# A change to a kernel

A Trainium2 kernel in Tile. Each change is traced through the code before it is run; then its result is given, and at the end why.

## The inputs

From the reference program:

~~~python
D_MODEL = 1024
BATCH = 1
SEQ = 256
DEPTH = 2
D_MIX = D_MODEL
HEAD_DIM = 64
N_FOX_HEADS = 4
N_GMLP_GROUPS = 4
N_NSA_HEADS = 4
N_NSA_KV = 1
N_POOL_GROUPS = 4
W_FOX = N_FOX_HEADS * HEAD_DIM
W_GMLP = N_GMLP_GROUPS * HEAD_DIM
W_NSA = N_NSA_HEADS * HEAD_DIM
W_POOL = N_POOL_GROUPS * HEAD_DIM
W_NSA_KV = N_NSA_KV * HEAD_DIM
IN_SPLITS = (W_FOX, W_FOX, W_FOX, N_FOX_HEADS, W_GMLP, W_GMLP, W_NSA, W_NSA_KV, W_NSA_KV, W_NSA_KV, W_NSA_KV, W_NSA_KV, W_NSA_KV, 3 * N_NSA_HEADS, W_POOL)
N_IN = 3 * W_FOX + N_FOX_HEADS + 2 * W_GMLP + W_NSA + 6 * W_NSA_KV + 3 * N_NSA_HEADS + W_POOL
D_FF = 2816
ROPE_THETA = 500000.0
ROPE_DIM = HEAD_DIM // 4
Q_BLOCK = 128
NSA_Q_BLOCK = 64
GMLP_CHUNK = 128
CMP_LEN = 32
CMP_STRIDE = 16
CMP_HIDDEN = 256
SEL_LEN = 64
SEL_TOP = 16
WINDOW = 512
POOL_SIZES = (2, 4, 8, 16)
FFN_RES_WEIGHT = 0.5
EPS = 1e-6
NEG_INF = -1e30
SEL_FORCE = 1e3
kernel_name = 'hybrid_fox_gmlp_nsa_pool_macaron'
F32 = jnp.float32
~~~

The reference program's inputs, by name, type and shape:

~~~text
x: float32 [1, 256, 1024]
ffn1_norm: float32 [2, 1024]
ffn1_w1: float32 [2, 1024, 2816]
ffn1_w3: float32 [2, 1024, 2816]
ffn1_w2: float32 [2, 2816, 1024]
mix_norm: float32 [2, 1024]
w_in: float32 [2, 1024, 2192]
w_out: float32 [2, 1024, 1024]
fox_f_bias: float32 [2, 4]
fox_q_norm: float32 [2, 64]
fox_k_norm: float32 [2, 64]
gmlp_v_norm: float32 [2, 256]
gmlp_w_s: float32 [2, 4, 128, 128]
gmlp_b_s: float32 [2, 4, 128]
nsa_q_norm: float32 [2, 64]
nsa_kc_norm: float32 [2, 64]
nsa_ks_norm: float32 [2, 64]
nsa_kw_norm: float32 [2, 64]
nsa_cmp_pos_k: float32 [2, 32, 64]
nsa_cmp_k_w1: float32 [2, 2048, 256]
nsa_cmp_k_w2: float32 [2, 256, 64]
nsa_cmp_pos_v: float32 [2, 32, 64]
nsa_cmp_v_w1: float32 [2, 2048, 256]
nsa_cmp_v_w2: float32 [2, 256, 64]
nsa_gate_bias: float32 [2, 12]
pool_w: float32 [2, 4, 64, 64]
pool_scale: float32 [2, 256]
ffn2_norm: float32 [2, 1024]
ffn2_w1: float32 [2, 1024, 2816]
ffn2_w3: float32 [2, 1024, 2816]
ffn2_w2: float32 [2, 2816, 1024]
~~~

## The kernel

This version passes the check below. Parts that the changes do not touch are left out, as marked.

~~~python
from types import SimpleNamespace
import numpy as np
import concourse.bass as bass
import concourse.tile as tile
from concourse import mybir
from concourse._compat import with_exitstack
F32 = mybir.dt.float32
F32R = mybir.dt.float32r
AF = mybir.ActivationFunctionType
ALU = mybir.AluOpType
AX = mybir.AxisListType
PSUM = bass.MemoryType.PSUM
L = 2
T = 256
D = 1024
DFF = 2816
NM = DFF // 128
EPS = 1e-6
NEG = -1e30
NC = 15
NTILES = 35
_COLS = {}
_o = 0
for _n, _w in (("fq", 256), ("fk", 256), ("fv", 256), ("ff", 4), ("gu", 256), ("gv", 256), ("nq", 256),
               ("kc", 64), ("vc", 64), ("ks", 64), ("vs", 64), ("kw", 64), ("vw", 64), ("ng", 12), ("pz", 256)):
    _COLS[_n] = (_o, _w)
    _o += _w
NIN = _o
_GROUPS = {"A": ("kc", "vc", "gv"), "B": ("nq", "ks", "kw"), "D": ("fv", "vs", "vw", "ff", "ng"), "C": ("fq", "fk")}
_GW = {g: sum(_COLS[n][1] for n in ns) for g, ns in _GROUPS.items()}
_KORD = (2, 3, 6, 7, 4, 5, 0, 1)
def _offsets(items):
    at, o = {}, 0
    for n, w in items:
        at[n] = (o, w)
        o += w
    return at, o
_PAR, _NPAR = _offsets((("mix_g", 8), ("ffn2_g", 8), ("fgq", 1), ("fgk", 1), ("ngain", 384),
                        ("gvn", 256), ("bs", 256), ("bias16", 16), ("pos", 32), ("pscale", 2), ("kcn", 64),
                        ("cw2", 256), ("wsT", 512), ("pw", 256)))
_CON, _NCON = _offsets((("mask", 256),
                        ("rope", 64), ("crope", 32), ("cmask", 32), ("crow", 2), ("eighth", 14),
                        ("band", 1088), ("stack", 16)))
@with_exitstack
def tile_macaron(ctx, tc, xT, g0, const0, consts, params, w13, w2, wA, wB, wD, wC, wE, wcmp, wo, out):
    nc = tc.nc
    def pool(name, bufs, **kw):
        return ctx.enter_context(tc.tile_pool(name=name, bufs=bufs, **kw))
# ... lines 49 to 52 left out
    at = pool("at", 6)
    w1p = pool("w1p", 1)
    tiles = pool("tiles", NTILES)
    banks = pool("banks", 8, space=PSUM)
    def bank_a():
        a = banks.tile([128, 512], F32, name="a", tag="bank")
        return a
    def bank_h():
        h = banks.tile([128, 512], F32, name="h", tag="bank")
        return h
    def s2():
        s = tiles.tile([128, 512], F32, name="s", tag="tile")
        return s
    def halves(s):
        return s.rearrange("p (a n) -> p a n", a=2)
    def split(src, n, cuts=2, loads=1):
        h = spl.tile([128, 2048], F32R)
        lo = spl.tile([128, 2048], F32R)
        r = raws.tile([128, 2048], F32)
        def part(a, b):
            nc.sync.dma_start(r[:, a:b], src[:, a:b])
            for i in range(a, b, n // cuts):
                c = slice(i, min(i + n // cuts, b))
                nc.scalar.activation(h[:, c], r[:, c], AF.Copy)
                nc.vector.tensor_tensor(lo[:, c], r[:, c], h[:, c].bitcast(F32), op=ALU.subtract)
        for i in range(loads):
            part(n * i // loads, n * (i + 1) // loads)
        return (h[:, :n], lo[:, :n]) if loads else (h[:, :n], lo[:, :n], part)
    def split_scaled(src, scale, n=T):
        hl = tiles.tile([128, 2 * n], F32R, name="hl", tag="tile")
        th, tl = hl[:, :n], hl[:, n:]
        if scale is None:
            nc.scalar.activation(th, src, AF.Copy)
            nc.vector.tensor_tensor(tl, src, th.bitcast(F32), op=ALU.subtract)
        else:
            nc.scalar.activation(th, src, AF.Copy, scale=scale)
            nc.vector.scalar_tensor_tensor(tl, src, scale, th.bitcast(F32), op0=ALU.mult, op1=ALU.subtract)
        return th, tl, hl
    def mm3(o, wgt, mov, start, stop):
        nc.tensor.matmul(o, wgt[0], mov[0], start=start, stop=False)
        nc.tensor.matmul(o, wgt[0], mov[1], start=False, stop=False)
        return nc.tensor.matmul(o, wgt[1], mov[0], start=False, stop=stop)
    def mm2(o, wgt, mov, start, stop):
        nc.tensor.matmul(o, wgt[0], mov[2], start=start, stop=False)
        return nc.tensor.matmul(o[:, :T], wgt[1], mov[0], start=False, stop=stop)
    g0t = const.tile([128, 8 * L], F32)
    x = const.tile([128, 8, T], F32)
# ... lines 100 to 105 left out
    for _ in range(5):
        nc.tensor.matmul(hot[:, :256], idle[:, :128], idle, start=True, stop=True)
    c0t = const.tile([128, 384], F32)
    cst = const.tile([128, _NCON], F32)
    ident, tri1 = c0t[:, 0:128], c0t[:, 128:384]
    tri, ones = tri1[:, 0:128], tri1[:, 128:256]
    def C(name, p=128):
        o, w = _CON[name]
        return cst[0:p, o:o + w]
    mhalf = const.tile([128, 16], F32)
    nc.vector.memset(mhalf, -0.5)
    mask = C("mask")
    kcz = const.tile([128, 2, 16], F32)
    vbd = const.tile([128, 2, 128], F32)
    pcm = const.tile([128, 8, 32], F32)
# ... lines 121 to 123 left out
    def inv_rms(ss, n, width, p=128):
        ms = wk.tile([128, 16], F32)
        nc.gpsimd.tensor_scalar(ms[:p, :width], ss, 1.0 / n, EPS, op0=ALU.mult, op1=ALU.add)
        iv = wk.tile([128, 16], F32)
        nc.gpsimd.tensor_tensor(iv[:p, :width], ms[:p, :width], mhalf[:p, :width], op=ALU.pow)
        return iv[:p, :width]
    class Norm:
        def __init__(self, gain):
            self.gain, self.xs, self.sq = gain, [], []
        def chunk(self, k):
            self.operand(k)
            self.square(k)
        def operand(self, k):
            self.xs.append(split_scaled(x[:, k, :], self.gain[:, k:k + 1]))
        def square(self, k):
            if k % 2:
                j = s2()
                nc.scalar.activation(j, x[:, k - 1:k + 1, :].rearrange("p a n -> p (a n)"), AF.Square)
                self.sq.append(j)
            if k % 4 == 3:
                b, a = self.sq.pop(), self.sq.pop()
                nc.gpsimd.tensor_tensor(a, a, b, op=ALU.add)
                self.sq.append(a)
        def total(self):
            a, b = self.sq
            nc.gpsimd.tensor_tensor(a, a, b, op=ALU.add)
            nc.gpsimd.tensor_tensor(a[:, 0:T], a[:, 0:T], a[:, T:2 * T], op=ALU.add)
            self.sq = [a]
        def rstd(self):
            a, = self.sq
            p = bank_h()
            for t in range(2):
                nc.tensor.matmul(p[:, t:t + 1], a[:, 128 * t:128 * t + 128], ones[:, 0:1], start=True, stop=True)
            ms = wk.tile([128, 2], F32)
            nc.vector.tensor_scalar(ms, p[:, 0:2], 1.0 / D, EPS, op0=ALU.mult, op1=ALU.add)
            rs = wk.tile([128, 2], F32)
            nc.gpsimd.tensor_tensor(rs, ms, mhalf[:, 0:2], op=ALU.pow)
            return rs
    def finish(k, accs, factor, norm):
        for acc in accs:
            nc.vector.scalar_tensor_tensor(x[:, k, :], acc, factor, x[:, k, :], op0=ALU.mult, op1=ALU.add)
        if norm is not None:
            norm.chunk(k)
        else:
            nc.sync.dma_start(out[:, k, :], x[:, k, :])
    def bcast_rows(rstd):
        p = bank_h()
        for t in range(2):
            nc.tensor.transpose(p[:, 128 * t:128 * t + 128], rstd[:, t:t + 1].to_broadcast([128, 128]), ident)
        rb = wk.tile([128, T], F32)
        nc.vector.tensor_copy(rb, p[:, :T])
        return rb
    def ffn(l, f, norm, gain, at_step):
# ... lines 177 to 179 left out
        w13s, hid, w2s, st = {}, {}, {}, {}
        def up_products(m, k):
            h, lo = w13s[m]
            for j in range(2):
                c = slice(256 * k + 128 * j, 256 * k + 128 * j + 128)
                ins = mm2(st[m][j], (h[:, c], lo[:, c]), norm.xs[k], k == 0, k == 7)
            return ins
# ... lines 187 to 211 left out
        def up(m, mid={}):
            w13s[m] = split(w13[l, f, m], 2048, cuts=4 if m < 3 else 2, loads=2 if first and m == 2 else 1)
            for fn in at_step.get(m, ()):
                fn()
            st[m] = [bank_h(), bank_h()]
            for k in range(8):
                ins = up_products(m, k)
                if k in mid:
                    with tc.issue_after(ins.ins):
                        mid[k]()
        def act(m):
            hr = halves(s2())
            for j in range(2):
                nc.scalar.activation(hr[:, j, :], st[m][j][:, T:], AF.Copy)
                nc.vector.tensor_tensor(hr[:, j, :], st[m][j][:, :T], hr[:, j, :], op=ALU.add)
            nc.vector.tensor_tensor(hr, hr, st["rb"].unsqueeze(1).to_broadcast([128, 2, T]), op=ALU.mult)
            gt = hr[:, 0, :]
            nc.scalar.activation(gt, gt, AF.Silu)
            nc.vector.tensor_tensor(gt, gt, hr[:, 1, :], op=ALU.mult)
            hid[m] = split_scaled(gt, None)
        def w2_slot(i):
            w2s[i] = split(w2[l, f, i], 2048, cuts=2)
        def down(c):
            acc = bank_a()
            for m in range(NM):
                i, o = divmod(NM * c + m, 16)
                if i not in w2s:
                    w2_slot(i)
                s = slice(128 * o, 128 * o + 128)
                mm2(acc, (w2s[i][0][:, s], w2s[i][1][:, s]), hid[m], m == 0, m == NM - 1)
            return halves(acc)
        def sums():
            st["rstd"] = norm.rstd()
        def rows():
            st["rb"] = bcast_rows(st["rstd"])
            act(0)
            act(1)
        for m in range(NM):
            if not (first and m < 2):
                up(m, ({5: sums, 7: rows} if first else {3: rows}) if m == 2 else {})
            elif m == 0:
                up_first()
            if m == 1 and not first:
                norm.total()
                sums()
            if m > 1:
                act(m)
        nxt = None if gain is None else Norm(gain)
        for c in range(8):
            acc = down(c)
            finish(c, (acc[:, 0, :], acc[:, 1, :]), 0.5, nxt)
        return nxt
    def mixer(l, norm, par):
        def Pm(name, p=128):
            o, w = _PAR[name]
            return par[0:p, o:o + w]
        xs = norm.xs
        oT = {}
        e = SimpleNamespace()
        def scales():
            norm.total()
            e.rstd = norm.rstd()
            rs8 = wk.tile([128, 2, 14], F32)
            for t in range(2):
                nc.gpsimd.tensor_scalar(rs8[:, t, :], C("eighth"), e.rstd[:, t:t + 1], None, op0=ALU.mult)
            e.rs8 = rs8
        def project(wg, n, ps):
            for q in range(2):
                h, lo = split(wg[q], 4 * n)
                for kk in range(4):
                    k = 4 * q + kk
                    s = slice(n * kk, n * kk + n)
                    for t in range(2):
                        tok = slice(128 * t, 128 * t + 128)
                        mm3(ps[t][:, :n], (xs[k][0][:, tok], xs[k][1][:, tok]), (h[:, s], lo[:, s]), k == 0, k == 7)
                    yield
        def projected(wg, n):
            ps = [bank_a(), bank_a()]
            for _ in project(wg, n, ps):
                pass
            return ps
        def head_scales(ps, nh, width, col):
            hs = wk.tile([128, 2, 8], F32)
            for t in range(2):
                sq = s2()
                nc.scalar.activation(sq[:, :width], ps[t][:, :width], AF.Square, scale=e.rstd[:, t:t + 1])
                nc.vector.tensor_reduce(hs[:, t, :nh], sq[:, :width].rearrange("p (h d) -> p h d", d=64),
                                        op=ALU.add, axis=AX.X)
            hi = wk.tile([128, 2, 8], F32)
            nc.gpsimd.tensor_scalar(hi[:, :, :nh], hs[:, :, :nh], 1.0 / 64, EPS, op0=ALU.mult, op1=ALU.add)
            hr = wk.tile([128, 2, 8], F32, name="hrt")
            nc.gpsimd.tensor_tensor(hr[:, :, :nh], hi[:, :, :nh],
                                    mhalf.rearrange("p (a b) -> p a b", a=2)[:, :, :nh], op=ALU.pow)
            ht = wk.tile([128, 2, 8], F32)
            nc.gpsimd.tensor_tensor(ht[:, :, :nh], hr[:, :, :nh], e.rs8[:, :, col:col + nh], op=ALU.mult)
            return ht
        def head_norm(ps, ht, nh, width):
            nt = [s2(), s2()]
            for t in range(2):
                nc.vector.tensor_tensor(nt[t][:, :width].rearrange("p (h d) -> p h d", d=64),
                                        ps[t][:, :width].rearrange("p (h d) -> p h d", d=64),
                                        ht[:, t, :nh].unsqueeze(2).to_broadcast([128, nh, 64]), op=ALU.mult)
            return nt
        def transposed(blocks):
            p = bank_h()
            for i, b in enumerate(blocks):
                nc.tensor.transpose(p[:, 128 * i:128 * i + 128], b, ident)
            return halves(p)
        def a_proj():
            e.pA = projected(wA[l], 384)
        def a_evac():
            kcv = halves(s2())
            gv = halves(s2())
            for t in range(2):
                nc.scalar.activation(kcv[:, t, 0:128], e.pA[t][:, 0:128], AF.Copy, scale=e.rstd[:, t:t + 1])
                nc.vector.tensor_scalar(kcv[:, t, 128:192], e.pA[t][:, 0:64], e.rstd[:, t:t + 1], None, op0=ALU.mult)
                nc.scalar.activation(gv[:, t, :], e.pA[t][:, 128:384], AF.Gelu_apprx_tanh, scale=e.rstd[:, t:t + 1])
            e.kcv, e.gv = kcv, gv
        def cmp_windows():
            pk = transposed([e.kcv[:, t, 64 * a:64 * a + 128] for a in range(2) for t in range(2)])
            pos = Pm("pos").rearrange("p (a s) -> p a s", a=2)
            e.blk, e.hid = [], {}
            for a in range(2):
                blk = s2()
                nc.gpsimd.memset(blk, 0.0)
                blk = blk.rearrange("p (s n) -> p s n", s=16)
                for par2 in range(2):
                    rows = slice(64 * par2, 64 * par2 + 64)
                    src = pk[rows, a ^ par2, :].rearrange("p (n l) -> p l n", l=16)[:, par2::2, :]
                    for half in range(2):
                        pp = slice(8 * half, 8 * half + 8)
                        nc.vector.tensor_tensor(blk[rows, pp, 0:NC], src[:, :, half:half + NC],
                                                pos[rows, a, pp].unsqueeze(2).to_broadcast([64, 8, NC]), op=ALU.add)
                e.blk.append(blk)
        def cmp_hidden(a, q):
            if q == 0:
                e.hid[a] = bank_h()
            p = e.hid[a]
            r = raws.tile([128, 2048], F32)
            nc.sync.dma_start(r, wcmp[l, a, q])
            for s in range(8):
                i = s % 4
                nc.tensor.matmul(p[32 * i:32 * i + 32, 0:256], e.blk[a][:, 8 * q + s, :], r[:, 256 * s:256 * s + 256],
                                 start=q == 0 and s < 4, stop=q == 1 and s >= 4)
            if q == 1:
                hid = s2()[:, 0:256]
                nc.vector.tensor_copy(hid, p[:, 0:256])
                e.hid[a] = hid
        def cmp_gelu(a):
            hid = e.hid[a]
            p = bank_h().rearrange("p (h n) -> p h n", h=2)
            for hb in range(2):
                nc.tensor.matmul(p[:, hb, 0:NC], hid[:, 128 * hb:128 * hb + 128], C("stack")[:, 0:NC],
                                 start=True, stop=True)
            if a == 0:
                ch = w1p.tile([128, 2, 16], F32)
                nc.scalar.activation(ch[:, :, 0:NC], p[:, :, 0:NC], AF.Gelu_apprx_tanh)
                e.ch = ch
            else:
                chv = w1p.tile([128, 2, 4, 32], F32)
                nc.gpsimd.memset(chv, 0.0)
                for hb in range(2):
                    e.gelu = nc.scalar.activation(chv[:, hb, :, 0:NC], p[:, hb, 0:NC].unsqueeze(1).to_broadcast([128, 4, NC]),
                                         AF.Gelu_apprx_tanh)
                e.chv = chv
        def cmp_out():
            cw2 = Pm("cw2").rearrange("p (a h d) -> p a h d", a=2, h=2)
            pv = bank_h()
            for hb in range(2):
                nc.tensor.matmul(pv[:, 0:64], e.chv[:, hb].rearrange("p g n -> p (g n)"), cw2[:, 1, hb, :],
                                 start=hb == 0, stop=hb == 1)
            for g in range(4):
                rows = slice(32 * g, 32 * g + 32)
                nc.vector.tensor_copy(vbd[rows, g // 2, 64 * (g % 2):64 * (g % 2) + 64], pv[rows, 0:64])
            pkc = bank_h()
            for hb in range(2):
                nc.tensor.matmul(pkc[0:NC, 0:64], e.ch[:, hb, 0:NC], cw2[:, 0, hb, :], start=hb == 0, stop=hb == 1)
            kss = wk.tile([128, 1], F32)
            kcn = w1p.tile([16, 128], F32)
            nc.scalar.activation(kcn[0:NC, 64:128], pkc[0:NC, 0:64], AF.Square, accum_out=kss[0:NC, :])
            kiv = inv_rms(kss[0:NC, :], 64, 1, NC)
            nc.vector.scalar_tensor_tensor(kcn[0:NC, 0:64], pkc[0:NC, 0:64], kiv, Pm("kcn", NC), op0=ALU.mult,
                                           op1=ALU.mult)
            cr = C("crope", NC).rearrange("p (a c) -> p a c", a=2)
            ct = w1p.tile([16, 32], F32)
            nc.vector.tensor_tensor(ct[0:NC, 0:16], kcn[0:NC, 0:16], cr[:, 0, :], op=ALU.mult)
            nc.vector.tensor_tensor(ct[0:NC, 16:24], kcn[0:NC, 8:16], cr[:, 1, 0:8], op=ALU.mult)
            nc.vector.tensor_tensor(ct[0:NC, 24:32], kcn[0:NC, 0:8], cr[:, 1, 8:16], op=ALU.mult)
            nc.vector.tensor_tensor(kcn[0:NC, 0:16], ct[0:NC, 0:16], ct[0:NC, 16:32], op=ALU.add)
            nc.vector.tensor_copy(kcn[0:NC, 64:128], kcn[0:NC, 0:64])
            e.kcn = kcn
        def cmp_keys():
            p = bank_h()
            nc.tensor.transpose(p[:, 0:NC], e.kcn[0:NC, :], ident[0:NC, 0:NC])
            for par2 in range(2):
                rows = slice(64 * par2, 64 * par2 + 64)
                nc.vector.tensor_copy(kcz[rows, par2, 0:NC], p[rows, 0:NC])
        def u_proj():
            h, lo = split(wE[l, 0], 2048)
            pu = halves(bank_h())
            for c in range(2):
                for k in range(8):
                    s = slice(256 * k + 128 * c, 256 * k + 128 * c + 128)
                    mm3(pu[:, c, :], (h[:, s], lo[:, s]), xs[k], k == 0, k == 7)
            e.pu = pu
        def u_evac():
            rb = bcast_rows(e.rstd)
            uT = halves(s2())
            nc.vector.tensor_tensor(uT, e.pu, rb.unsqueeze(1).to_broadcast([128, 2, 256]), op=ALU.mult)
            nc.scalar.activation(uT, uT, AF.Gelu_apprx_tanh)
            e.uT = uT
        def gate_norm():
            gsq = halves(s2())
            nc.scalar.activation(gsq, e.gv, AF.Square)
            gss = wk.tile([128, 8], F32)
            nc.vector.tensor_reduce(gss, gsq.rearrange("p t (g d) -> p (t g) d", d=64), op=ALU.add, axis=AX.X)
            giv = inv_rms(gss, 64, 8)
            gvn = halves(s2())
            nc.vector.tensor_tensor(gvn.rearrange("p t (g d) -> p (t g) d", d=64),
                                    e.gv.rearrange("p t (g d) -> p (t g) d", d=64),
                                    giv.unsqueeze(2).to_broadcast([128, 8, 64]), op=ALU.mult)
            nc.vector.tensor_tensor(gvn, gvn, Pm("gvn").unsqueeze(1).to_broadcast([128, 2, 256]), op=ALU.mult)
            e.gvn = gvn
        def gate_weights():
            wsT = s2().rearrange("p (g t) -> p g t", g=4)
            nc.vector.tensor_tensor(wsT, Pm("wsT").rearrange("p (g t) -> p g t", g=4),
                                    tri.unsqueeze(1).to_broadcast([128, 4, 128]), op=ALU.mult)
            e.wsT = wsT
        def gate_mix():
            pg = halves(bank_h())
            for t in range(2):
                for g in range(4):
                    rows = slice(64 * (g % 2), 64 * (g % 2) + 64)
                    nc.tensor.matmul(pg[rows, g // 2, 128 * t:128 * t + 128], e.gvn[:, t, 64 * g:64 * g + 64],
                                     e.wsT[:, g, :], start=True, stop=True)
            go = halves(s2())
            bs = Pm("bs").rearrange("p (c n) -> p c n", c=2)
            for c in range(2):
                nc.vector.tensor_tensor(go[:, c, :].rearrange("p (t n) -> p t n", t=2),
                                        pg[:, c, :].rearrange("p (t n) -> p t n", t=2),
                                        bs[:, c, :].unsqueeze(1).to_broadcast([128, 2, 128]), op=ALU.add)
            nc.vector.tensor_tensor(go, go, e.uT, op=ALU.mult)
            for c in range(2):
                oT[2 + c] = split_scaled(go[:, c, :], None)
        def z_proj():
            h, lo = split(wE[l, 1], 2048)
            pz = halves(bank_h())
            for t in range(2):
                tok = slice(128 * t, 128 * t + 128)
                for k in range(8):
                    s = slice(256 * k, 256 * k + 256)
                    mm3(pz[:, t, :], (xs[k][0][:, tok], xs[k][1][:, tok]), (h[:, s], lo[:, s]), k == 0, k == 7)
            z = halves(s2())
            for t in range(2):
                nc.scalar.activation(z[:, t, :], pz[:, t, :], AF.Copy, scale=e.rstd[:, t:t + 1])
            e.z = z
        def pool_mix():
            band = C("band").rearrange("p (g n) -> p g n", g=4)
            pp = halves(bank_h())
            for g in range(4):
                o = pp[64 * (g % 2):64 * (g % 2) + 64, g // 2, :]
                zg = slice(64 * g, 64 * g + 64)
                nc.tensor.matmul(o[:, 0:128], e.z[:, 0, zg], band[:, g, 0:128], start=True, stop=False)
                nc.tensor.matmul(o[:, 128:256], e.z[:, 1, zg], band[:, g, 128:256], start=False, stop=False)
                nc.tensor.matmul(o[:, 128:144], e.z[:, 0, zg], band[:, g, 256:272], start=False, stop=True)
            po = halves(s2())
            nc.scalar.activation(po, pp, AF.Copy)
            e.po = po
        def pool_out():
            pw = Pm("pw").rearrange("p (c e) -> p c e", c=2)
            py = halves(bank_h())
            for c in range(2):
                nc.tensor.matmul(py[:, c, :], pw[:, c, :], e.po[:, c, :], start=True, stop=True)
            for c in range(2):
                oT[6 + c] = split_scaled(py[:, c, :], Pm("pscale")[:, c:c + 1])
        def b_proj():
            e.pB = projected(wB[l], 384)
        def b_stats():
            e.hB = head_scales(e.pB, 6, 384, 8)
        def b_post():
            nt = head_norm(e.pB, e.hB, 6, 384)
            nqk = w1p.tile([128, 2, 448], F32)
            nq = nqk[:, :, 0:384].rearrange("p t (h d) -> p t h d", d=64)
            for t in range(2):
                nc.vector.tensor_tensor(nqk[:, t, 0:384], nt[t][:, 0:384], Pm("ngain"), op=ALU.mult)
            ra = w1p.tile([128, 2, 6, 16], F32)
            rc = w1p.tile([128, 2, 6, 16], F32)
            def tab(i, c0, c1):
                return rope[:, i, :, c0:c1].unsqueeze(2).to_broadcast([128, 2, 6, c1 - c0])
            nc.vector.tensor_tensor(ra, nq[:, :, :, 0:16], tab(0, 0, 16), op=ALU.mult)
            nc.vector.tensor_tensor(rc[:, :, :, 0:8], nq[:, :, :, 8:16], tab(1, 0, 8), op=ALU.mult)
            nc.vector.tensor_tensor(rc[:, :, :, 8:16], nq[:, :, :, 0:8], tab(1, 8, 16), op=ALU.mult)
            nc.vector.tensor_tensor(nq[:, :, :, 0:16], ra, rc, op=ALU.add)
            nc.vector.tensor_copy(nqk[:, :, 384:448], nqk[:, :, 256:320])
            e.nqk = nqk
        def b_heads():
            nqT, nkT = halves(s2()), halves(s2())
            p = transposed([e.nqk[:, t, 128 * i:128 * i + 128] for i in range(2) for t in range(2)])
            nc.scalar.activation(nqT, p, AF.Copy)
            p = transposed([e.nqk[:, t, 256 + 64 * i:384 + 64 * i] for i in range(2) for t in range(2)])
            nc.scalar.activation(nkT, p, AF.Copy)
            e.nqT, e.nkT = nqT, nkT
        def d_proj():
            e.pD = projected(wD[l], 400)
        def d_post():
            v = [s2(), s2()]
            gl = w1p.tile([128, 2, 16], F32)
            for t in range(2):
                nc.vector.scalar_tensor_tensor(gl[:, t, :], e.pD[t][:, 384:400], e.rstd[:, t:t + 1], Pm("bias16"),
                                               op0=ALU.mult, op1=ALU.add)
                nc.scalar.activation(v[t][:, 0:384], e.pD[t][:, 0:384], AF.Copy, scale=e.rstd[:, t:t + 1])
            e.v, e.gl = v, gl
        def gates():
            gate = w1p.tile([128, 2, 12], F32)
            with tc.issue_after(e.gelu.ins):
                tables = nc.scalar.preload_act_table_set("natural_log_exp_and_others")
            with tc.issue_after(tables.ins):
                nc.scalar.activation(gate, e.gl[:, :, 4:16], AF.Exp, scale=-1.0)
            nc.vector.tensor_scalar(gate, gate, 1.0, None, op0=ALU.add)
            nc.vector.reciprocal(gate, gate)
            zf = e.gl[:, :, 0:4]
            lf = w1p.tile([128, 2, 4], F32)
            nc.vector.scalar_tensor_tensor(lf, zf, -1.0, zf, op0=ALU.mult, op1=ALU.min)
            nc.scalar.activation(lf, lf, AF.Exp)
            nc.scalar.activation(lf, lf, AF.Ln, bias=1.0)
            nc.vector.scalar_tensor_tensor(lf, zf, 0.0, lf, op0=ALU.min, op1=ALU.subtract)
            e.lf, e.g4 = lf, gate.rearrange("p t (h b) -> p t h b", b=3)
        def forget_sums():
            pc = bank_h()
            nc.tensor.matmul(pc[:, 0:4], tri, e.lf[:, 0, :], start=True, stop=True)
            nc.tensor.matmul(pc[:, 4:8], ones, e.lf[:, 0, :], start=True, stop=False)
            nc.tensor.matmul(pc[:, 4:8], tri, e.lf[:, 1, :], start=False, stop=True)
            ncc = wk.tile([128, 2, 4], F32)
            nc.vector.tensor_scalar(ncc.rearrange("p t h -> p (t h)"), pc[:, 0:8], -1.0, None, op0=ALU.mult)
            e.ncc = ncc
        def fox_bias(pair):
            p = halves(bank_h())
            for i in range(2):
                for t in range(2):
                    nc.tensor.transpose(p[:, i, 128 * t:128 * t + 128],
                                        e.ncc[:, t, 2 * pair + i:2 * pair + i + 1].to_broadcast([128, 128]), ident)
            b0, b1 = halves(s2()), halves(s2())
            nc.vector.tensor_tensor(b0[:, :, 0:128], p[:, :, 0:128], mask[:, 128:256].unsqueeze(1)
                                    .to_broadcast([128, 2, 128]), op=ALU.add)
            nc.vector.tensor_tensor(b1, p, mask.unsqueeze(1).to_broadcast([128, 2, 256]), op=ALU.add)
            e.bias = [(b0[:, i, 0:128], b1[:, i, :]) for i in range(2)]
        def c_proj():
            e.pC = [bank_a(), bank_a()]
            yield from project(wC[l], 512, e.pC)
        def c_stats():
            e.hC = head_scales(e.pC, 8, 512, 0)
        def c_post():
            e.fqk = head_norm(e.pC, e.hC, 8, 512)
        def c_heads():
            fqT, fkT = halves(s2()), halves(s2())
            p = transposed([e.fqk[t][:, 128 * i:128 * i + 128] for i in range(2) for t in range(2)])
            nc.scalar.activation(fqT, p, AF.Copy, scale=Pm("fgq"))
            p = transposed([e.fqk[t][:, 256 + 128 * i:384 + 128 * i] for i in range(2) for t in range(2)])
            nc.scalar.activation(fkT, p, AF.Copy, scale=Pm("fgk"))
            e.fqT, e.fkT = fqT, fkT
        def cmp_scores():
            p = bank_h()
            for t in range(2):
                for pair in range(2):
                    o = 32 * (2 * t + pair)
                    nc.tensor.matmul(p[:, o:o + 32].rearrange("p (a n) -> p a n", a=2)[:, :, 0:NC],
                                     e.nqT[:, pair, 128 * t:128 * t + 128], kcz[:, :, 0:NC], start=True, stop=True)
            sc = w1p.tile([128, 2, 4, 16], F32)
            nc.vector.tensor_tensor(sc[:, :, :, 0:NC],
                                    p[:, 0:128].rearrange("p (t h n) -> p t h n", t=2, h=4)[:, :, :, 0:NC],
                                    C("cmask").rearrange("p (t n) -> p t n", t=2)[:, :, 0:NC].unsqueeze(2)
                                    .to_broadcast([128, 2, 4, NC]), op=ALU.add)
            sc8 = sc.rearrange("p t h n -> p (t h) n")[:, :, 0:NC]
            cmx = wk.tile([128, 8], F32)
            nc.vector.tensor_reduce(cmx, sc8, op=ALU.max, axis=AX.X)
            nc.vector.tensor_tensor(sc8, sc8, cmx.unsqueeze(2).to_broadcast([128, 8, NC]), op=ALU.subtract)
            nc.scalar.activation(sc8, sc8, AF.Exp)
            csm = wk.tile([128, 8], F32)
            nc.vector.tensor_reduce(csm, sc8, op=ALU.add, axis=AX.X)
            crv = wk.tile([128, 2, 4], F32)
            nc.vector.reciprocal(crv.rearrange("p t h -> p (t h)"), csm)
            nc.vector.tensor_tensor(crv, crv, e.g4[:, :, :, 0], op=ALU.mult)
            nc.vector.tensor_tensor(crv, crv, C("crow").unsqueeze(2).to_broadcast([128, 2, 4]), op=ALU.mult)
            nc.vector.tensor_tensor(pcm[:, :, 0:NC], sc8,
                                    crv.rearrange("p t h -> p (t h)").unsqueeze(2).to_broadcast([128, 8, NC]),
                                    op=ALU.mult)
        def cmp_weights():
            p = bank_h()
            for t in range(2):
                nc.tensor.transpose(p[:, 128 * t:128 * t + 128],
                                    pcm[:, 4 * t:4 * t + 4, :].rearrange("p h n -> p (h n)"), ident)
            pcT = w1p.tile([128, 256], F32)
            nc.scalar.activation(pcT, p[:, 0:256], AF.Copy)
            e.pcT = pcT
        half_rows = (slice(0, 64), slice(64, 128))
        tcols = (slice(0, 128), slice(128, 384))
        def scores(jb):
            q, ks = jb.qk()
            if jb.branch is None:
                fox_bias(jb.pair)
            s = [bank_h(), bank_h()]
            for t, c in enumerate(tcols):
                for i, rows in enumerate(half_rows):
                    nc.tensor.matmul(s[i][:, c], q[rows, 128 * t:128 * t + 128], ks[i][rows, 0:128 * t + 128],
                                     start=True, stop=True)
            bias = e.bias if jb.branch is None else [(mask[:, 128:256], mask)] * 2
            jb.s = [s2(), s2()]
            jb.sm = at.tile([128, 2, 2], F32, name="sm")
            nm = at.tile([128, 2, 2], F32, name="nm")
            for i in range(2):
                for t, c in enumerate(tcols):
                    nc.vector.tensor_tensor_reduce(out=jb.s[i][:, c], in0=s[i][:, c], in1=bias[i][t], op0=ALU.add,
                                                   op1=ALU.min, scale=-1.0, scalar=3e38, accum_out=nm[:, t, i:i + 1])
                    nc.scalar.activation(jb.s[i][:, c], jb.s[i][:, c], AF.Exp, scale=-1.0, bias=nm[:, t, i:i + 1],
                                         accum_out=jb.sm[:, t, i:i + 1])
        def weights(jb):
            rv = at.tile([128, 2, 2], F32, name="rv")
            nc.vector.reciprocal(rv, jb.sm)
            if jb.branch is not None:
                nc.vector.tensor_tensor(rv, rv, e.g4[:, :, 2 * jb.pair:2 * jb.pair + 2, jb.branch], op=ALU.mult)
            jb.pT = []
            for i in range(2):
                for t, c in enumerate(tcols):
                    nc.vector.tensor_scalar(jb.s[i][:, c], jb.s[i][:, c], rv[:, t, i:i + 1], None, op0=ALU.mult)
                p = bank_h()
                for n in range(3):
                    nc.tensor.transpose(p[:, 128 * n:128 * n + 128], jb.s[i][:, 128 * n:128 * n + 128], ident)
                pT = s2()
                nc.scalar.activation(pT[:, 0:384], p[:, 0:384], AF.Copy)
                jb.pT.append(pT)
        def values(jb):
            if jb.branch != 2:
                e.acc[jb.pair] = bank_a()
            acc = e.acc[jb.pair]
            for tj, c, o in ((0, slice(0, 256), 0), (1, slice(256, 384), 128)):
                for i, rows in enumerate(half_rows):
                    nc.tensor.matmul(acc[rows, o:256], e.v[tj][:, jb.v[i]:jb.v[i] + 64], jb.pT[i][:, c],
                                     start=jb.branch != 2 and tj == 0, stop=jb.branch is None and tj == 1)
        def done(jb):
            acc = e.acc[jb.pair]
            if jb.branch is not None:
                nc.tensor.matmul(acc[:, 0:256], vbd[:, jb.pair, :], e.pcT, start=False, stop=True)
            oT[jb.pair + (0 if jb.branch is None else 4)] = split_scaled(acc[:, 0:256], None)
        e.acc = {}
        jobs = [SimpleNamespace(pair=pair, branch=br, v=(192 + 64 * br,) * 2,
                                qk=lambda pair=pair, br=br: (e.nqT[:, pair, :], (e.nkT[:, br - 1, :], e.nkT[:, 2 - br, :])))
                for pair in range(2) for br in (1, 2)]
        jobs += [SimpleNamespace(pair=pair, branch=None, v=(128 * pair, 128 * pair + 64),
                                 qk=lambda pair=pair: (e.fqT[:, pair, :], (e.fkT[:, pair, :],) * 2))
                 for pair in range(2)]
        def out_part(d, q, accs):
            h, lo = split(wo[l, d, q], 2048)
            for kk in range(4):
                for c in range(4):
                    s = slice(512 * kk + 128 * c, 512 * kk + 128 * c + 128)
                    mm3(accs[c // 2][:, c % 2, :], (h[:, s], lo[:, s]), oT[_KORD[4 * q + kk]],
                        q == 0 and kk == 0 and c % 2 == 0, q == 1 and kk == 3 and c % 2 == 1)
                    yield
        def fill(gen, n):
            for _ in range(n):
                next(gen, None)
        gate_weights()
        a_proj()
        scales()
        a_evac()
        u_proj()
        cmp_windows()
        cmp_hidden(0, 0)
        u_evac()
        d_proj()
        gate_norm()
        cmp_hidden(0, 1)
        d_post()
        cmp_hidden(1, 0)
        cmp_gelu(0)
        b_proj()
        b_stats()
        cmp_hidden(1, 1)
        b_post()
        z_proj()
        cmp_gelu(1)
        gates()
        b_heads()
        cq = c_proj()
        scores(jobs[0])
        gate_mix()
        fill(cq, 3)
        cmp_out()
        scores(jobs[1])
        fill(cq, 2)
        weights(jobs[0])
        forget_sums()
        cmp_keys()
        fill(cq, 4)
        c_stats()
        scores(jobs[2])
        weights(jobs[1])
        values(jobs[0])
        pool_mix()
        c_post()
        cmp_scores()
        scores(jobs[3])
        weights(jobs[2])
        values(jobs[1])
        c_heads()
        pool_out()
        cmp_weights()
        scores(jobs[4])
        weights(jobs[3])
        done(jobs[1])
        values(jobs[2])
        wacc = [halves(bank_a()), halves(bank_a())]
        w00 = out_part(0, 0, wacc)
        fill(w00, 5)
        scores(jobs[5])
        weights(jobs[4])
        values(jobs[3])
        done(jobs[3])
        fill(w00, 6)
        weights(jobs[5])
        values(jobs[4])
        done(jobs[4])
        fill(w00, 6)
        wacc1 = [halves(bank_a()), halves(bank_a())]
        w10 = out_part(1, 0, wacc1)
        fill(w10, 8)
        values(jobs[5])
        done(jobs[5])
        fill(w10, 9)
        nxt = Norm(Pm("ffn2_g"))
        for d, accs in ((0, wacc), (1, wacc1)):
            for _ in out_part(d, 1, accs):
                pass
            for c in range(4):
                finish(4 * d + c, (accs[c // 2][:, c % 2, :],), 1.0, nxt)
        return nxt
    norm = None
    for l in range(L):
        par = const.tile([128, _NPAR], F32, name="par")
        steps = {6: [lambda: nc.sync.dma_start(par, params[l])]}
        if l == 0:
            steps[1] = [lambda: nc.sync.dma_start(c0t, const0)]
            steps[10] = [lambda: nc.sync.dma_start(cst, consts)]
        o, w = _PAR["mix_g"]
        norm = ffn(l, 0, norm, par[:, o:o + w], steps)
        norm = mixer(l, norm, par)
        norm = ffn(l, 1, norm, None if l == L - 1 else g0t[:, 8 * l + 8:8 * l + 16], {})
def _constants():
    f = np.float32
    s, t = np.arange(128)[:, None], np.arange(128)[None, :]
    c = {}
    c["mask"] = np.concatenate([np.zeros((128, 128)), np.where(t <= s, 0.0, NEG)], 1)
    first = np.concatenate([np.eye(128), s <= t, np.ones((128, 128))], 1).astype(f)
    inv = f(500000.0) ** (-np.arange(8, dtype=f) * f(2.0) / f(16))
    def tables(pos):
        ang = (pos.astype(f)[:, None] * inv[None, :]).astype(np.float64)
        return np.concatenate([np.cos(ang)] * 2, 1), np.concatenate([-np.sin(ang), np.sin(ang)], 1)
    co, si = tables(np.arange(T))
    c["rope"] = np.stack([co.reshape(2, 128, 16), si.reshape(2, 128, 16)]).transpose(2, 0, 1, 3).reshape(128, 64)
    end = np.arange(NC) * 16 + 31
    co, si = tables(end)
    c["crope"] = np.zeros((128, 32))
    c["crope"][:NC] = np.concatenate([co, si], 1)
    tok = (np.arange(2)[None, :] * 128 + np.arange(128)[:, None])
    cm = np.where(end[None, None, :] <= tok[:, :, None], 0.0, NEG)
    c["cmask"] = np.concatenate([cm, np.zeros((128, 2, 1))], 2).reshape(128, 32)
    c["crow"] = (tok >= 31).astype(f)
    c["eighth"] = np.tile(np.array([0.125] * 4 + [1.0] * 4 + [0.125] * 4 + [1.0] * 2), (128, 1))
# ... lines 780 to 791 left out
def _pack(a):
# ... lines 793 to 798 left out
    p["fgq"] = np.tile(a["fox_q_norm"], (1, 2))[:, :, None]
    p["fgk"] = np.tile(a["fox_k_norm"], (1, 2))[:, :, None]
    p["ngain"] = rep(np.concatenate([np.tile(a["nsa_q_norm"], (1, 4)), a["nsa_ks_norm"], a["nsa_kw_norm"]], 1))
# ... lines 802 to 824 left out
    def group(names):
        w = rows(np.concatenate([win[n] for n in names], 2))
        return w.reshape(L, 128, 2, -1).transpose(0, 2, 1, 3)
# ... lines 828 to 843 left out
def kernel(**inputs):
# ... lines 845 to 848 left out
    for name, a in _pack(inputs).items():
        a = np.ascontiguousarray(a)
        arrays[f"in_{name}_dram"] = a
        args.append(nc.dram_tensor(f"in_{name}_dram", a.shape, mybir.dt.from_np(a.dtype), kind="ExternalInput").ap())
    args.append(nc.dram_tensor("out_0_dram", (128, 8, T), F32, kind="ExternalOutput").ap())
# ... lines 854 to 858 left out
~~~

## The check

Each version is built for the chip and then run in the instruction-level simulator with its race detector on. The run must end, and the outputs must be finite and agree with the reference within bounds. A version can fail by a data race, a semaphore race, a deadlock, NaN or inf, wrong values, a read of memory that it has not written, or a refusal by the build. The simulator fills memory that was never written with NaN and refuses most reads of bytes that still belong to an earlier tile. Tile gives a tile its slot at its first write; tiles of one tag take their slots in the order in which the code first writes them, while other ready work may be reordered; a deadlock over slots is found when the kernel is built.

## Change 1, to the kernel above

~~~diff
--- before.py
+++ after.py
@@ -28,7 +28,7 @@
 NIN = _o
 _GROUPS = {"A": ("kc", "vc", "gv"), "B": ("nq", "ks", "kw"), "D": ("fv", "vs", "vw", "ff", "ng"), "C": ("fq", "fk")}
 _GW = {g: sum(_COLS[n][1] for n in ns) for g, ns in _GROUPS.items()}
-_KORD = (2, 3, 6, 7, 4, 5, 0, 1)
+_KORD = (2, 3, 6, 7, 0, 1, 4, 5)
 def _offsets(items):
     at, o = {}, 0
     for n, w in items:
@@ -275,7 +275,8 @@
             for t in range(2):
                 nc.gpsimd.tensor_scalar(rs8[:, t, :], C("eighth"), e.rstd[:, t:t + 1], None, op0=ALU.mult)
             e.rs8 = rs8
-        def project(wg, n, ps):
+        def project(wg, n):
+            ps = [bank_a(), bank_a()]
             for q in range(2):
                 h, lo = split(wg[q], 4 * n)
                 for kk in range(4):
@@ -284,11 +285,6 @@
                     for t in range(2):
                         tok = slice(128 * t, 128 * t + 128)
                         mm3(ps[t][:, :n], (xs[k][0][:, tok], xs[k][1][:, tok]), (h[:, s], lo[:, s]), k == 0, k == 7)
-                    yield
-        def projected(wg, n):
-            ps = [bank_a(), bank_a()]
-            for _ in project(wg, n, ps):
-                pass
             return ps
         def head_scales(ps, nh, width, col):
             hs = wk.tile([128, 2, 8], F32)
@@ -318,7 +314,7 @@
                 nc.tensor.transpose(p[:, 128 * i:128 * i + 128], b, ident)
             return halves(p)
         def a_proj():
-            e.pA = projected(wA[l], 384)
+            e.pA = project(wA[l], 384)
         def a_evac():
             kcv = halves(s2())
             gv = halves(s2())
@@ -357,23 +353,28 @@
                 hid = s2()[:, 0:256]
                 nc.vector.tensor_copy(hid, p[:, 0:256])
                 e.hid[a] = hid
-        def cmp_gelu(a):
-            hid = e.hid[a]
-            p = bank_h().rearrange("p (h n) -> p h n", h=2)
+        def cmp_gelu():
+            x = bank_h()[:, 0:64].rearrange("p (a h n) -> p a h n", a=2, h=2)[:, :, :, 0:NC]
+            for a in range(2):
+                for hb in range(2):
+                    nc.tensor.matmul(x[:, a, hb, :], e.hid[a][:, 128 * hb:128 * hb + 128], C("stack")[:, 0:NC],
+                                     start=True, stop=True)
+            g = w1p.tile([128, 2, 2, 16], F32, name="g")[:, :, :, 0:NC]
+            nc.scalar.activation(g, x, AF.Square)
+            nc.vector.tensor_scalar(g, g, 0.044715, 1.0, op0=ALU.mult, op1=ALU.add)
+            nc.vector.tensor_tensor(g, x, g, op=ALU.mult)
+            nc.vector.tensor_scalar(g, g, -50.0, None, op0=ALU.max)
+            nc.scalar.activation(g, g, AF.Exp, scale=-1.5957691216057308)
+            nc.vector.tensor_scalar(g, g, 1.0, None, op0=ALU.add)
+            nc.vector.reciprocal(g, g)
+            ch = w1p.tile([128, 2, 16], F32)
+            nc.vector.tensor_tensor(ch[:, :, 0:NC], x[:, 0], g[:, 0], op=ALU.mult)
+            chv = w1p.tile([128, 2, 4, 32], F32)
+            nc.gpsimd.memset(chv, 0.0)
             for hb in range(2):
-                nc.tensor.matmul(p[:, hb, 0:NC], hid[:, 128 * hb:128 * hb + 128], C("stack")[:, 0:NC],
-                                 start=True, stop=True)
-            if a == 0:
-                ch = w1p.tile([128, 2, 16], F32)
-                nc.scalar.activation(ch[:, :, 0:NC], p[:, :, 0:NC], AF.Gelu_apprx_tanh)
-                e.ch = ch
-            else:
-                chv = w1p.tile([128, 2, 4, 32], F32)
-                nc.gpsimd.memset(chv, 0.0)
-                for hb in range(2):
-                    e.gelu = nc.scalar.activation(chv[:, hb, :, 0:NC], p[:, hb, 0:NC].unsqueeze(1).to_broadcast([128, 4, NC]),
-                                         AF.Gelu_apprx_tanh)
-                e.chv = chv
+                nc.vector.tensor_tensor(chv[:, hb, :, 0:NC], x[:, 1, hb].unsqueeze(1).to_broadcast([128, 4, NC]),
+                                        g[:, 1, hb].unsqueeze(1).to_broadcast([128, 4, NC]), op=ALU.mult)
+            e.ch, e.chv = ch, chv
         def cmp_out():
             cw2 = Pm("cw2").rearrange("p (a h d) -> p a h d", a=2, h=2)
             pv = bank_h()
@@ -418,7 +419,7 @@
             rb = bcast_rows(e.rstd)
             uT = halves(s2())
             nc.vector.tensor_tensor(uT, e.pu, rb.unsqueeze(1).to_broadcast([128, 2, 256]), op=ALU.mult)
-            nc.scalar.activation(uT, uT, AF.Gelu_apprx_tanh)
+            e.gelu = nc.scalar.activation(uT, uT, AF.Gelu_apprx_tanh)
             e.uT = uT
         def gate_norm():
             gsq = halves(s2())
@@ -485,7 +486,7 @@
             for c in range(2):
                 oT[6 + c] = split_scaled(py[:, c, :], Pm("pscale")[:, c:c + 1])
         def b_proj():
-            e.pB = projected(wB[l], 384)
+            e.pB = project(wB[l], 384)
         def b_stats():
             e.hB = head_scales(e.pB, 6, 384, 8)
         def b_post():
@@ -512,7 +513,7 @@
             nc.scalar.activation(nkT, p, AF.Copy)
             e.nqT, e.nkT = nqT, nkT
         def d_proj():
-            e.pD = projected(wD[l], 400)
+            e.pD = project(wD[l], 400)
         def d_post():
             v = [s2(), s2()]
             gl = w1p.tile([128, 2, 16], F32)
@@ -525,15 +526,15 @@
             gate = w1p.tile([128, 2, 12], F32)
             with tc.issue_after(e.gelu.ins):
                 tables = nc.scalar.preload_act_table_set("natural_log_exp_and_others")
-            with tc.issue_after(tables.ins):
-                nc.scalar.activation(gate, e.gl[:, :, 4:16], AF.Exp, scale=-1.0)
-            nc.vector.tensor_scalar(gate, gate, 1.0, None, op0=ALU.add)
-            nc.vector.reciprocal(gate, gate)
             zf = e.gl[:, :, 0:4]
             lf = w1p.tile([128, 2, 4], F32)
             nc.vector.scalar_tensor_tensor(lf, zf, -1.0, zf, op0=ALU.mult, op1=ALU.min)
-            nc.scalar.activation(lf, lf, AF.Exp)
-            nc.scalar.activation(lf, lf, AF.Ln, bias=1.0)
+            with tc.issue_after(tables.ins):
+                nc.scalar.activation(gate, e.gl[:, :, 4:16], AF.Exp, scale=-1.0)
+                nc.scalar.activation(lf, lf, AF.Exp)
+                nc.scalar.activation(lf, lf, AF.Ln, bias=1.0)
+            nc.vector.tensor_scalar(gate, gate, 1.0, None, op0=ALU.add)
+            nc.vector.reciprocal(gate, gate)
             nc.vector.scalar_tensor_tensor(lf, zf, 0.0, lf, op0=ALU.min, op1=ALU.subtract)
             e.lf, e.g4 = lf, gate.rearrange("p t (h b) -> p t h b", b=3)
         def forget_sums():
@@ -556,8 +557,7 @@
             nc.vector.tensor_tensor(b1, p, mask.unsqueeze(1).to_broadcast([128, 2, 256]), op=ALU.add)
             e.bias = [(b0[:, i, 0:128], b1[:, i, :]) for i in range(2)]
         def c_proj():
-            e.pC = [bank_a(), bank_a()]
-            yield from project(wC[l], 512, e.pC)
+            e.pC = project(wC[l], 512)
         def c_stats():
             e.hC = head_scales(e.pC, 8, 512, 0)
         def c_post():
@@ -661,89 +661,90 @@
                  for pair in range(2)]
         def out_part(d, q, accs):
             h, lo = split(wo[l, d, q], 2048)
-            for kk in range(4):
-                for c in range(4):
-                    s = slice(512 * kk + 128 * c, 512 * kk + 128 * c + 128)
-                    mm3(accs[c // 2][:, c % 2, :], (h[:, s], lo[:, s]), oT[_KORD[4 * q + kk]],
-                        q == 0 and kk == 0 and c % 2 == 0, q == 1 and kk == 3 and c % 2 == 1)
-                    yield
-        def fill(gen, n):
+            for c, kk in [(c, kk) for k2 in (0, 2) for c in range(4) for kk in (k2, k2 + 1)]:
+                s = slice(512 * kk + 128 * c, 512 * kk + 128 * c + 128)
+                mm3(accs[c // 2][:, c % 2, :], (h[:, s], lo[:, s]), oT[_KORD[4 * q + kk]],
+                    q == 0 and kk == 0 and c % 2 == 0, q == 1 and kk == 3 and c % 2 == 1)
+                yield
+        def fill(gen, n=16):
             for _ in range(n):
                 next(gen, None)
+        N0, N1, N2, N3, F0, F1 = jobs
         gate_weights()
         a_proj()
         scales()
         a_evac()
         u_proj()
+        u_evac()
         cmp_windows()
-        cmp_hidden(0, 0)
-        u_evac()
         d_proj()
         gate_norm()
-        cmp_hidden(0, 1)
         d_post()
-        cmp_hidden(1, 0)
-        cmp_gelu(0)
+        gates()
+        c_proj()
+        c_stats()
+        forget_sums()
         b_proj()
+        c_post()
         b_stats()
-        cmp_hidden(1, 1)
+        cmp_hidden(0, 0)
+        c_heads()
+        scores(F0)
         b_post()
         z_proj()
-        cmp_gelu(1)
-        gates()
+        scores(F1)
+        cmp_hidden(0, 1)
+        weights(F0)
+        gate_mix()
+        cmp_hidden(1, 0)
         b_heads()
-        cq = c_proj()
-        scores(jobs[0])
-        gate_mix()
-        fill(cq, 3)
+        pool_mix()
+        values(F0)
+        scores(N0)
+        weights(F1)
+        cmp_hidden(1, 1)
+        pool_out()
+        done(F0)
+        scores(N1)
+        cmp_gelu()
+        values(F1)
+        done(F1)
+        wacc = [halves(bank_a()), halves(bank_a())]
+        w00, w01 = out_part(0, 0, wacc), out_part(0, 1, wacc)
+        fill(w00, 4)
+        weights(N0)
+        fill(w00, 4)
         cmp_out()
-        scores(jobs[1])
-        fill(cq, 2)
-        weights(jobs[0])
-        forget_sums()
+        scores(N2)
+        values(N0)
+        fill(w00, 4)
+        weights(N1)
+        fill(w00)
         cmp_keys()
-        fill(cq, 4)
-        c_stats()
-        scores(jobs[2])
-        weights(jobs[1])
-        values(jobs[0])
-        pool_mix()
-        c_post()
+        scores(N3)
+        values(N1)
+        fill(w01, 4)
+        weights(N2)
         cmp_scores()
-        scores(jobs[3])
-        weights(jobs[2])
-        values(jobs[1])
-        c_heads()
-        pool_out()
+        fill(w01, 4)
+        wacc1 = [halves(bank_a()), halves(bank_a())]
+        w10, w11 = out_part(1, 0, wacc1), out_part(1, 1, wacc1)
+        fill(w10, 4)
+        values(N2)
+        weights(N3)
+        fill(w10, 6)
         cmp_weights()
-        scores(jobs[4])
-        weights(jobs[3])
-        done(jobs[1])
-        values(jobs[2])
-        wacc = [halves(bank_a()), halves(bank_a())]
-        w00 = out_part(0, 0, wacc)
-        fill(w00, 5)
-        scores(jobs[5])
-        weights(jobs[4])
-        values(jobs[3])
-        done(jobs[3])
-        fill(w00, 6)
-        weights(jobs[5])
-        values(jobs[4])
-        done(jobs[4])
-        fill(w00, 6)
-        wacc1 = [halves(bank_a()), halves(bank_a())]
-        w10 = out_part(1, 0, wacc1)
-        fill(w10, 8)
-        values(jobs[5])
-        done(jobs[5])
-        fill(w10, 9)
+        fill(w10)
+        values(N3)
+        done(N1)
+        done(N3)
+        fill(w11, 8)
         nxt = Norm(Pm("ffn2_g"))
-        for d, accs in ((0, wacc), (1, wacc1)):
-            for _ in out_part(d, 1, accs):
-                pass
-            for c in range(4):
-                finish(4 * d + c, (accs[c // 2][:, c % 2, :],), 1.0, nxt)
+        for d, gen, accs in ((0, w01, wacc), (1, w11, wacc1)):
+            for half in range(2):
+                fill(gen, 4)
+                for i in range(2):
+                    finish(4 * d + 2 * half + i, (accs[half][:, i, :],), 1.0, nxt)
         return nxt
     norm = None
     for l in range(L):
~~~

### Trace

1. The hunks in order.
 - `_KORD` becomes (2,3,6,7,0,1,4,5).
 - `project` stops being a generator, makes its own two banks and returns them; `projected` goes. `a_proj`, `b_proj`, `d_proj` and `c_proj` call it.
 - `cmp_gelu` handles both `a` at once: one bank `x`, a new `w1p` tile `g`, a sigmoid built from Exp, and products into `ch` and `chv`.
 - `u_evac` now sets `e.gelu`.
 - `gates` reorders its Vector lines and puts three activations behind `tables`.
 - `out_part` walks pairs of `kk`; `fill` defaults to 16.
 - The stage order is rewritten, with FOX jobs first. The final loop finishes half an accumulator pair at a time.

2. `cmp_gelu` shapes. `x` is columns 0:64 of a bank as (a 2, h 2, n 16), cut to 15. Four matmuls write [128,15] at element offsets 0, 16, 32, 48, each `start=True, stop=True`. Does a later start destroy an earlier product? The Trainium skill's PSUM page says `first_mm` clears bits and not data, and nothing accumulates here, so all four survive. Column 15 of each block is unwritten, and every reader uses `0:NC`.

3. `cmp_gelu` values. Square gives x²; the next lines give 1+0.044715x², times x, then max with -50. Exp at scale -1.5957691 is then at most exp(79.8), about 4.6e34, inside fp32. A large positive argument gives 0. Adding 1 and taking the reciprocal yields sigmoid(2·0.79788·(x+0.044715x³)), and times x that is tanh-form GELU. No inf arises.

4. `cmp_gelu` operands. `tensor_tensor(g, x, g)` and the `ch` and `chv` products each have one PSUM and one SBUF tensor, within the one-PSUM-input rule on that page. Outputs are fp32 in SBUF. There are at most three free dims. The GpSimd memset touches only SBUF `chv`; it and the products overlap, so Tile orders them. `e.hid[a]` is an SBUF tile once `cmp_hidden(a,1)` has run, and both runs precede `cmp_gelu()`. The local `x` shadows the residual inside this function only. `g` costs 256 bytes.

5. Activation tables. Could a Gelu run after the preload of `natural_log_exp_and_others`? The remaining Gelus of the mixer are `gv` in `a_evac` and `uT` in `u_evac`. The preload is issued after the second. The first needs only `pA` and `rstd`, while the second also waits for the later u products and `rb`; code priority puts it earlier. Nothing in program text makes that an explicit edge, but dependency readiness and priority both point the same way. `cmp_gelu` no longer needs the Gelu set. In `gates`, `lf` is computed by Vector before its Exp, then Ln, both behind `tables`; `gate` is summed and inverted after its Exp.

6. Names against the new order.
 - `gates` reads `e.gl` (`d_post`, just before).
 - `forget_sums` reads `e.lf` (`gates`).
 - `c_heads` reads `e.fqk` (`c_post`); `scores(F0)` reads `fqT`, `fkT`, `ncc`, all set.
 - `scores(N0)` follows `b_heads`; `gate_mix` follows `gate_norm`, `u_evac`, `gate_weights`.
 - `cmp_out`, `cmp_keys`, `cmp_scores`, `cmp_weights` come in that order, and `done(N1)` follows all, so `vbd` and `pcT` exist.
 Each name has its writer first.

7. `e.acc` is keyed by pair and shared by FOX and NSA. Does a NSA job overwrite a live FOX entry? `values(F0)`, `done(F0)`, `values(F1)`, `done(F1)` all precede `values(N0)`. `values(N0)` rebinds entry 0, and N1 accumulates there with no start; N2 and N3 use entry 1. `done(N1)` and `done(N3)` close them. No clash. `e.bias` is rebuilt by each FOX `scores`.

8. `out_part` counts. The list is c0k0, c0k1, c1k0 … c3k1 (8 items), then the same with kk 2,3. w00 takes 4+4+4 and the rest, 16; oT 2,3,6,7 come from `gate_mix` and `pool_out`, earlier. w01 takes 8 before the end, on oT[0], oT[1] only, set by `done(F0)`, `done(F1)`. w10 takes 4+6+6. w11 takes 8, again oT 0,1. The last loop's `fill(gen, 4)` runs c0k2, c0k3, c1k2, c1k3, then c2 and c3, using oT 4,5 after both `done` calls. `finish` thus reads complete sums.

9. Start flags there. In bank 0, c0k0 starts and clears the bank; c1k0, with start False, finds bits clear and overwrites, as the PSUM page states. c2k0 does the same in the other bank. The last write to each bank is c odd, kk 3, q 1, which carries stop.

10. Could the eight banks deadlock? Walk of live banks: pC 2 + pB 2 = 4; pB 2 + H0 + bias bank + two scores = 6; H1 + acc0 + two scores = 4. At `weights(N2)` there are wacc 2 + acc0 + two transposes = 5. After `wacc1` there are 4 + acc0 + acc1 = 6, and `weights(N3)` adds two for 8. `cmp_weights` needs one after those copies free theirs. The peak is 8, and every release at it needs no further bank, so no cycle.

11. The 35 `tile` slots. Through `z_proj` eight `xs` stay. With `wsT`, `uT`, two `blk`, `gvn`, two `v` there are 15; `c_post` and the squares of `b_stats` bring 19; `scores(F0)` reaches 21. Afterwards `xs` frees 8. Late in the mixer, oT 8, job tiles and the new Norm stay well below 35. The join with the previous FFN holds 22 hidden + 8 xs + 2 + `wsT`= 33.

12. Split slots. w01 stays open while w10, then w11, runs: two pairs of `h`, `lo` live, and no third before w01 ends. The `spl` size is in left-out lines 49 to 52, so a size of one cannot be excluded from print. The FFN's deferred `part` form suggests streamed pairs but proves nothing.

13. Small pools. `ht` goes C stats, C post, then B stats, B post: one live. `rs`, `rs8`, `ncc` have one tile per mixer. `sm` never exceeds three live of six: N1, N2 and N3 queue at most two or three.

14. `_KORD` must match the packing of `wo`, whose lines in `_pack` are left out. The constant sits at module level, and its printed kernel use is consistent; the packing side cannot be read.

15. Weighing. No fault is found. The riskiest new access is `w01` being left half done beside `w10` and `w11`, with c1 overwriting on cleared bits; the list order and step 9's flags close the sums. The residual doubt is unseen packing and `spl` size. A pass is forecast.

Verdict before the run: it passes the check (chance of passing: 86 in 100).

### Result

The version passed the check. It also gave the right result on a Trainium2 chip.

## Why change 1 passed

A near version produced NaN or inf:

~~~text
NonfiniteError: dt.float32@g_2609_set:[[64, 128], [16, 4], [1, 15]]_acted has 46 nonfinite elements, 0.5989583333333334%
~~~

From that version to this one:

~~~diff
--- before.py
+++ after.py
@@ -364,6 +364,7 @@
             nc.vector.tensor_scalar(g, g, 0.044715, 1.0, op0=ALU.mult, op1=ALU.add)
             nc.vector.tensor_tensor(g, x, g, op=ALU.mult)
+            nc.vector.tensor_scalar(g, g, -50.0, None, op0=ALU.max)
             nc.scalar.activation(g, g, AF.Exp, scale=-1.5957691216057308)
-            nc.vector.tensor_scalar(g, g, 1e30, 1.0, op0=ALU.min, op1=ALU.add)
+            nc.vector.tensor_scalar(g, g, 1.0, None, op0=ALU.add)
             nc.vector.reciprocal(g, g)
             ch = w1p.tile([128, 2, 16], F32)
@@ -741,7 +742,8 @@
         nxt = Norm(Pm("ffn2_g"))
         for d, gen, accs in ((0, w01, wacc), (1, w11, wacc1)):
-            for c in range(4):
-                fill(gen, 2)
-                finish(4 * d + c, (accs[c // 2][:, c % 2, :],), 1.0, nxt)
+            for half in range(2):
+                fill(gen, 4)
+                for i in range(2):
+                    finish(4 * d + 2 * half + i, (accs[half][:, i, :],), 1.0, nxt)
         return nxt
     norm = None
~~~

The easiest place to break is the hand-built GELU in `cmp_gelu`. For a strongly negative hidden value, `nc.scalar.activation(g, g, AF.Exp, scale=-1.5957691216057308)` sees a large positive product, and fp32 Exp overflows near 88.7, which is reached once x(1+0.044715x²) falls below about -55.6.

The line that keeps it right is `nc.vector.tensor_scalar(g, g, -50.0, None, op0=ALU.max)`, placed before the Exp. The exponent is then at most 79.8, and e^79.8 is about 4.5e34. Adding 1 and taking the reciprocal leaves a finite value near 2e-35, so the product with x is practically zero, as GELU should be there.

The near version lacks that line and limits only after the Exp, with `1e30, 1.0, op0=ALU.min, op1=ALU.add`. The message names `g`, with the suffix `_acted`, and an access of 128 × 4 × 15 = 7680 elements, the `0:NC` part of the tile; 46 of 7680 is 0.599 percent, as printed. Two activations write `g`; the Square is the same in the version that passed, which leaves the Exp. So the check met the overflow in the Exp's output itself, before the later min could hide it. The rule comes from the message: an intermediate inf fails even if a following line would cap it.

The second hunk changes when `finish` reads the accumulators; the message does not point there. What the near version gives on a chip is not run.

The trace in hindsight. Step 3 decided it: it followed the clamp into the Exp and bounded the result.

Step 3 says "about 4.6e34"; e^79.8 is about 4.5e34.

Step 10 says "After `wacc1` there are 4 + acc0 + acc1 = 6" and adds two for 8. The first `fill(w10, 4)` writes only `accs[0]`, so at `weights(N3)` the count is 3 + 2 = 5, then 7; the fourth accumulator bank comes with `fill(w10, 6)`.

Step 11 counts "22 hidden + 8 xs + 2 + `wsT`= 33". `square(7)` holds three tiles before its add, so the bound is 34, still under 35.

Steps 12 and 14 rested on left-out lines; the pass shows that the `spl` size suffices, that the packing agrees with `_KORD`, and that the slots do not deadlock; it does not show what the size is.

To carry over. When a library activation is replaced by an explicit Exp form, check that the argument is clamped before the Exp or otherwise stays below about 88.7, since a min applied afterwards does not stop this check from meeting the inf.
